# A change to a kernel

A Trainium2 kernel in Tile. Each change is traced through the code before it is run; then its result is given, and at the end why.

## The inputs

From the reference program:

~~~python
D_MODEL = 1024
BATCH = 1
SEQ = 2048
DEPTH = 1
MIX_WIDTH = D_MODEL
ATTN_WIDTH = MIX_WIDTH // 2
HEAD_DIM = 64
N_HEADS = ATTN_WIDTH // HEAD_DIM
SSM_WIDTH = MIX_WIDTH - ATTN_WIDTH
SSM_GROUP = 16
N_SSM_GROUPS = SSM_WIDTH // SSM_GROUP
STATE_DIM = 64
Q_BLOCK = 128
D_FF = ((8 * D_MODEL // 3 + 127) // 128) * 128
CONV_WIDTH = 3
IN_COLS = 3 * ATTN_WIDTH + N_HEADS + SSM_WIDTH
N_MOD = 6
EPS = 1e-6
NEG_INF = -1e30
kernel_name = "fox_s5_hymba_convffn_adaln"
_drawn_inputs = setup_inputs
def setup_inputs(seed: int = 0) -> dict:
    key = jax.random.key(seed)
    ks = jax.random.split(key, 26)
    f32 = jnp.float32
    nrm = lambda k, shp, s: jax.random.normal(k, shp, f32) * s
    L, D, G, P, C = DEPTH, D_MODEL, N_SSM_GROUPS, STATE_DIM, SSM_GROUP
    a_im_base = math.pi * jnp.arange(P, dtype=f32)
    return {
        "x": nrm(ks[0], (BATCH, SEQ, D), 1.0),
        "c": nrm(ks[1], (BATCH, D), 1.0),
        "w_ada": nrm(ks[2], (L, D, N_MOD * D), 0.5 * D ** -0.5),
        "b_ada": nrm(ks[3], (L, N_MOD * D), 0.02),
        "g_mix": 1.0 + nrm(ks[4], (L, D), 0.02),
        "w_in": nrm(ks[5], (L, D, IN_COLS), D ** -0.5),
        "b_fgate": 3.0 + nrm(ks[6], (L, N_HEADS), 0.5),
        "a_re": -0.5 + nrm(ks[7], (L, G, P), 0.01),
        "a_im": a_im_base + nrm(ks[8], (L, G, P), 0.01),
        "log_dt": jax.random.uniform(ks[9], (L, G), f32, math.log(1e-3), math.log(1e-1)),
        "ssm_b_re": nrm(ks[10], (L, G, P, C), (2 * C) ** -0.5),
        "ssm_b_im": nrm(ks[11], (L, G, P, C), (2 * C) ** -0.5),
        "ssm_c_re": nrm(ks[12], (L, G, C, P), (2 * P) ** -0.5),
        "ssm_c_im": nrm(ks[13], (L, G, C, P), (2 * P) ** -0.5),
        "d_skip": nrm(ks[14], (L, G, C), 1.0),
        "w_glu": nrm(ks[15], (L, G, C, C), C ** -0.5),
        "b_glu": nrm(ks[16], (L, G, C), 0.02),
        "g_attn_out": 1.0 + nrm(ks[17], (L, ATTN_WIDTH), 0.02),
        "g_ssm_out": 1.0 + nrm(ks[18], (L, SSM_WIDTH), 0.02),
        "w_out": nrm(ks[19], (L, MIX_WIDTH, D), MIX_WIDTH ** -0.5),
        "g_ffn": 1.0 + nrm(ks[20], (L, D), 0.02),
        "w_up": nrm(ks[21], (L, D, 2 * D_FF), D ** -0.5),
        "conv_w": nrm(ks[22], (L, CONV_WIDTH, D_FF), CONV_WIDTH ** -0.5),
        "conv_b": nrm(ks[23], (L, D_FF), 0.02),
        "w_down": nrm(ks[24], (L, D_FF, D), D_FF ** -0.5),
        "g_final": 1.0 + nrm(ks[25], (D,), 0.02),
    }
def setup_inputs(seed=0):
    import zlib
    import numpy as np
    out = dict(_drawn_inputs(seed))
    spreads = {}
    factors = {'g_mix': 8.0,
     'a_re': 64.0,
     'a_im': 27.464,
     'log_dt': 34.68,
     'ssm_b_re': 37.496,
     'ssm_b_im': 41.488,
     'ssm_c_re': 35.288,
     'ssm_c_im': 40.336,
     'b_glu': 8.0,
     'g_attn_out': 25.982,
     'g_ssm_out': 24.509,
     'g_ffn': 8.0,
     'conv_b': 23.362,
     'g_final': 7.878}
    for name, (base, spread) in spreads.items():
        noise = np.random.default_rng([zlib.crc32(name.encode()), seed]).standard_normal(out[name].shape)
        drawn = base * np.exp(spread * noise) if base else spread * noise
        out[name] = __import__('jax').numpy.asarray(drawn.astype(out[name].dtype))
    for name, factor in factors.items():
        out[name] = (out[name] * factor).astype(out[name].dtype)
    return out
~~~

## The kernel

This version passes the check below. Parts that the changes do not touch are left out, as marked.

~~~python
import itertools
import math
from contextlib import ExitStack, contextmanager
import numpy as np
import concourse.bass as bass
import concourse.tile as tile
from concourse import mybir
from concourse.masks import make_identity
from concourse._compat import with_exitstack
F32 = mybir.dt.float32
F32R = mybir.dt.float32r
BF16 = mybir.dt.bfloat16
# ... lines 13 to 16 left out
PSUM = bass.MemoryType.PSUM
DRAM = bass.MemoryType.DRAM
P = 128
S = 2048
D = 1024
KT = D // P
NB = 4
TB = S // NB
H = 8
NG = 32
NPAIR = NG // 2
DFF = 2816
# ... lines 29 to 35 left out
XB = 6
OPD = 0
RT = 1
# ... lines 39 to 56 left out
    for cc, (c0, n) in enumerate(((1024, 256), (1280, 256), (1536, 264), (1800, 256))):
# ... lines 58 to 60 left out
class Weights:
# ... lines 62 to 93 left out
    def get_kept(self, off, n):
# ... lines 95 to 104 left out
        self.nc.scalar.copy(hi[:, :n], raw[:, :n])
        return hi, lo
@with_exitstack
def hybrid_layer(ctx, tc, x, c_t, w_ada, b_col, gains, w_flat, bf_row, a_re, a_im, log_dt,
                 sb_re, sb_im, sc_re, sc_im, dskip, glu, bglu, conv, out):
    nc = tc.nc
    V, A, G, T, Q = nc.vector, nc.scalar, nc.gpsimd, nc.tensor, nc.sync
    const = ctx.enter_context(tc.tile_pool(name="const", bufs=1))
    wpool = ctx.enter_context(tc.tile_pool(name="w", bufs=2))
    small = ctx.enter_context(tc.tile_pool(name="small", bufs=4))
# ... lines 115 to 130 left out
    ones = const.tile([P, 1], F32, name="ones")
    G.memset(ones, 1.0)
# ... lines 133 to 146 left out
    bcol = const.tile([P, 48], F32, name="bcol")
    Q.dma_start(bcol, b_col)
    ct = const.tile([P, 8], F32, name="ct")
    Q.dma_start(ct, c_t)
    mod = {k: const.tile([P, 8], F32, name=f"mod_{k}") for k in ("gm", "sm", "tm", "gf", "sf", "tf")}
    ss_att = const.tile([P, 4 * NB], F32, name="ss_att")
    r_x = ct
# ... lines 154 to 164 left out
        V.tensor_scalar(out=i, in0=v.bitcast(I32), scalar1=1, scalar2=None, op0=ALU.logical_shift_right)
        V.tensor_scalar(out=i, in0=i, scalar1=-1.0, scalar2=RSQRT_MAGIC, op0=ALU.mult, op1=ALU.add)
# ... lines 167 to 175 left out
    sil = const.tile([P, 8], F32, name="sil")
    A.activation(sil, ct, AF.Tanh, scale=0.5)
    V.tensor_scalar(out=sil, in0=sil, scalar1=1.0, scalar2=0.5, op0=ALU.add, op1=ALU.mult)
    V.tensor_tensor(out=sil, in0=sil, in1=ct, op=ALU.mult)
    def dt(name, shape):
        return dram.tile(shape, F32, name=name)
    qb_d = [dt(f"qb{b}", [H // 2, 2, P, TB]) for b in range(NB)]
    kb_d = [dt(f"kb{b}", [H // 2, 2, P, TB]) for b in range(NB)]
    cum_d = dt("cum", [2, H, S])
    v_d = [dt(f"v{b}", [4, P, H, 2, 64]) for b in range(NB)]
    u_d = dt("u_d", [S, 512])
    att_d = [dt(f"att{b}", [4, P, TB]) for b in range(NB)]
    ssm_d = [dt(f"ssm{b}", [TB, 512]) for b in range(NB)]
# ... lines 189 to 194 stand in the diff
    vfu_slots, qk_slots, out_slots, up_slots, dn_slots = [], [], [], [], []
    for _, n, _, kn in _in_slots():
        vfu_slots.append((off, n * kn, n)); off += P * n * kn
    for _ in range(8):
        qk_slots.append((off, 1024)); off += P * 1024
    for _ in range(8):
        out_slots.append((off, 1024)); off += P * 1024
# ... lines 202 to 208 left out
    def opened(stack, name, **kw):
        return stack.enter_context(tc.tile_pool(name=name, reuse_waits="tile", **kw))
# ... lines 211 to 214 left out
    vq_psum = opened(vqp_ctx, "vq_ps", bufs=1, space=PSUM, side="right")
    in_ctx = ExitStack()
    qs_psum = in_ctx.enter_context(tc.tile_pool(name="qs_ps", bufs=1, space=PSUM))
    in_ps = in_ctx.enter_context(tc.tile_pool(name="in_ps", bufs=1, space=PSUM))
    xp = in_ctx.enter_context(tc.tile_pool(name="x", bufs=3))
    st = in_ctx.enter_context(tc.tile_pool(name="stage", bufs=2))
    def proj_ps():
        return in_ps.tile([P, 512], F32, name="proj_ps", tag="proj", bufs=4)
    def misc_ps():
        return in_ps.tile([P, 512], F32, name="misc_ps", tag="misc", bufs=1)
    def prep_ps():
        return in_ps.tile([P, 512], F32, name="prep_ps", tag="prep", bufs=1)
    def vq_ps():
        return vq_psum.tile([P, 512], F32, name="vq_ps", tag="vq", bufs=1)
    def pair_ps(pool):
        n = itertools.count()
        return lambda: vq_ps() if next(n) % 2 else pool.tile([P, 512], F32, name="qs_ps", tag="qs", bufs=1)
# ... lines 232 to 248 left out
    def ada_first(between):
        ps_fns = (vq_ps, lambda: qs_psum.tile([P, TB], F32, name="ada_ps", tag="qs", bufs=1))
        for hf in range(2):
            cols, js = slice(hf * TB, (hf + 1) * TB), slice(hf * 4, hf * 4 + 4)
            ps = ps_fns[hf]()
            for k in range(KT):
                nm = "h_lo" if hf == 0 else "h_hi"
                wt = hp.tile([P, TB], F32, name="wada", tag=nm, bufs=9)
                Q.dma_start(wt, w_ada[1, k, :, cols])
                T.matmul(ps[0:1, :], lhsT=sil[:, k : k + 1], rhs=wt, start=(k == 0), stop=(k == KT - 1))
            between(hf)
            row = ap_.tile([P, D], F32, name="ada_acc", tag="ada_acc", bufs=2)[:, 0:TB]
            A.copy(row[0:1, :], ps[0:1, :])
            pc = prep_ps()
            for j in range(4):
                T.matmul(pc[:, j : j + 1], lhsT=row[0:1, j * P : (j + 1) * P], rhs=ones[0:1, 0:1], start=True, stop=True)
            gm = mod["gm"][:, js]
            V.tensor_tensor(out=gm, in0=pc[:, 0:4], in1=bcol[:, 8 + hf * 4 : 12 + hf * 4], op=ALU.add)
            V.scalar_tensor_tensor(out=gm, in0=gm, scalar=1.0, in1=gain[:, js], op0=ALU.add, op1=ALU.mult)
    def ada_acc(sec, E):
        acc = ap_.tile([P, D], F32, name="ada_acc", tag="ada_acc", bufs=2)
        for k in range(KT):
            wt = xp.tile([P, D], F32, name="wada", tag="xt", bufs=XB)
            Q.dma_start(wt, w_ada[sec, k])
            if k == 0:
                E.tensor_scalar(out=acc, in0=wt, scalar1=sil[:, 0:1], scalar2=None, op0=ALU.mult)
            else:
                E.scalar_tensor_tensor(out=acc, in0=wt, scalar=sil[:, k : k + 1], in1=acc, op0=ALU.mult, op1=ALU.add)
        return acc
    def ada_col(acc, ps_fn, sec, dst, j0=0, n=8):
        ps = ps_fn()
        for j in range(n):
            T.matmul(ps[:, j : j + 1], lhsT=acc[:, j * P : (j + 1) * P], rhs=ones[:, 0:1], start=True, stop=True)
        c0 = sec * 8 + j0
        V.tensor_tensor(out=dst, in0=ps[:, 0:n], in1=bcol[:, c0 : c0 + n], op=ALU.add)
    def fold_gain(dst, g0):
        V.scalar_tensor_tensor(out=dst, in0=dst, scalar=1.0, in1=gain[:, g0 : g0 + 8], op0=ALU.add, op1=ALU.mult)
    sq_pool = [xp]
    def sum_squares(acc, first, src, cols, eng, tmp=None):
        if first:
            A.activation(acc[:, cols], src, AF.Square)
        else:
            sq = sq_pool[-1].tile([P, TB], F32, name="sq", tag="sq", bufs=2)[:, cols] if tmp is None else tmp
            A.activation(sq, src, AF.Square)
            eng.tensor_tensor(out=acc[:, cols], in0=acc[:, cols], in1=sq, op=ALU.add)
    def sq_acc():
        return sq_pool[-1].tile([P, TB], F32, name="sq_acc", tag="sq_acc", bufs=2)
    def token_sums(ps, acc, s0, n):
        for i in range(n):
            T.matmul(ps[:, i : i + 1], lhsT=acc[:, (s0 + i) * P : (s0 + i + 1) * P], rhs=ones[:, 0:1],
                     start=True, stop=True)
    def over_channels(ps, r, n):
        for i in range(n):
            T.transpose(ps[:, i * P : (i + 1) * P], r[:, i : i + 1].broadcast_to([P, P]), ident)
    def norm_sums(acc, ps_fn, late=False):
        ps = ps_fn()
        token_sums(ps, acc, 0, 4)
        return rsqrt_mean(ps[:, 0:4], 4, D, late)
    def norm_factor(acc, ps_fn, direct=False, late=False):
        return spread(norm_sums(acc, ps_fn, late), ps_fn, direct)
    def spread(r, ps_fn, direct=False):
        ps = ps_fn()
        over_channels(ps, r, 4)
        if direct:
            return ps
        rt = sq_pool[-1].tile([P, TB], F32, name="rt", tag="rt", bufs=RT)
        A.copy(rt, ps)
        return rt
    def h_parts():
        return [hp.tile([P, TB], F32R, name=f"h_{nm}", tag=f"h_{nm}", bufs=9) for nm in ("hi", "lo")]
    def split_h(f, shift=None, parts=None):
        hi, lo = parts or h_parts()
        if shift is None:
            A.copy(hi, f)
            V.tensor_tensor(out=lo, in0=f, in1=hi.bitcast(F32), op=ALU.subtract)
        else:
            A.activation(hi, f, AF.Identity, bias=shift)
            V.scalar_tensor_tensor(out=lo, in0=f, scalar=shift, in1=hi.bitcast(F32), op0=ALU.add, op1=ALU.subtract)
# ... lines 327 to 329 left out
    def modulate(rows, rt, scale, shift, keep=None):
        res = []
        for k in range(KT):
            f = h_f()
            V.scalar_tensor_tensor(out=f, in0=rows[k // 2][:, k % 2], scalar=scale[:, k : k + 1], in1=rt,
                                   op0=ALU.mult, op1=ALU.mult)
            if keep is not None:
                Q.dma_start(keep[k], f)
            res.append(split_h(f, shift[:, k : k + 1]))
        return res
    def load_x(b):
        rows, acc = [], sq_acc()
        for j in range(4):
            xt = xp.tile([P, 2, TB], F32, name="xt", tag="xt", bufs=XB)
            Q.dma_start(xt, x[b, j])
# ... lines 345 to 354 stand in the diff
        for k in range(KT):
            hi, lo = h_parts()
            f, sc = rows[k // 2][:, k % 2], mod["gm"][:, k : k + 1]
            A.activation(hi, f, AF.Copy, scale=sc)
            V.scalar_tensor_tensor(out=lo, in0=f, scalar=sc, in1=hi.bitcast(F32), op0=ALU.mult, op1=ALU.subtract)
            res.append((hi, lo))
        return res
    sm_hl = [st.tile([P, 8], F32R, name=f"sm_{nm}", bufs=1) for nm in ("hi", "lo")]
    bf2 = st.tile([P, H], F32, name="bf2", bufs=1)
    cmask = st.tile([P, 16], F32, name="cmask", bufs=1)
    V.reduce_max(out=cmask, in_=ident.rearrange("k (r c) -> k c r", r=8), axis=AX.X)
    def u_shifts(wu):
        A.copy(sm_hl[0], mod["sm"])
        V.tensor_tensor(out=sm_hl[1], in0=mod["sm"], in1=sm_hl[0].bitcast(F32), op=ALU.subtract)
        for cc in (2, 3):
# ... lines 370 to 372 left out
            for k in range(KT):
                wh, wl = (t[:, (k % 4) * n : (k % 4 + 1) * n] for t in sl[k // 4])
                lh, ll = (t[:, k : k + 1].broadcast_to([P, P]) for t in sm_hl)
                for j, (lt, rt) in enumerate(((lh, wh), (lh, wl), (ll, wh))):
                    T.matmul(ps[:, 0:n], lhsT=lt, rhs=rt, start=(k == 0 and j == 0), stop=(k == KT - 1 and j == 2))
            c0 = 8 if cc == 2 else 0
            if cc == 2:
                V.tensor_tensor(out=bf2, in0=ps[:, 0:8], in1=bf, op=ALU.add)
            t = st.tile([P, 256], F32, name="ust", tag="ust").rearrange("p (g c) -> p g c", c=16)
            V.tensor_tensor(out=t, in0=ps[:, c0 : c0 + 256].rearrange("p (g c) -> p g c", c=16),
                            in1=cmask.unsqueeze(1).broadcast_to([P, 16, 16]), op=ALU.mult)
# ... lines 384 to 392 left out
    def token_rows(pss, h, s0, sl, n):
        for k in range(KT):
            hi, lo = h[k]
            wh, wl = sl[k // 4]
            c0 = (k % 4) * n
            for i, ps in enumerate(pss):
                ts = slice((s0 + i) * P, (s0 + i + 1) * P)
                lh, ll = hi[:, ts], lo[:, ts]
                for j, (lt, rt) in enumerate(((lh, wh), (lh, wl), (ll, wh))):
# ... lines 402 to 408 stand in the diff
            pss = [proj_ps() for _ in range(4)] if (b, cc) in ((2, 2),) else [None] * 4
            if pss[0] is not None:
                token_rows(pss, h, 0, sl, n)
            for s, ps in enumerate(pss):
                if ps is None:
                    ps = proj_ps()
# ... lines 415 to 424 stand in the diff
                copy(ust, ps[:, c0 : c0 + 256])
                t0 = b * TB + s * P
                Q.dma_start(u_d[t0 : t0 + P, (cc - 2) * 256 : (cc - 1) * 256], ust)
        return h
    def proj_qkv(b, h, vq_ps, hook=None, each=iter(())):
        def qk(ms):
            ws = [weights.get(*qk_slots[m]) for m in ms]
            pss = [vq_ps() for _ in ms]
            for k in range(KT):
                hi, lo = h[k]
                for (wh, wl), ps in zip(ws, pss):
                    a, bb = wh[:, k * P : (k + 1) * P], wl[:, k * P : (k + 1) * P]
                    for i, (lt, rt) in enumerate(((a, hi), (a, lo), (bb, hi))):
                        mark[0] = T.matmul(ps, lhsT=lt, rhs=rt, start=(k == 0 and i == 0), stop=(k == KT - 1 and i == 2))
            for m, ps in zip(ms, pss):
# ... lines 440 to 442 left out
                A.activation(hi, ps, AF.Copy, scale=sc)
# ... lines 444 to 454 left out
        for cc in range(2):
            sl = [weights.get(*vfu_slots[cc * 2 + kh][:2]) for kh in range(2)]
            for s in range(4):
                ps = vq_ps()
# ... lines 459 to 461 left out
                A.copy(vst[:, :, 0, :], pv)
# ... lines 463 to 473 left out
        V.tensor_scalar(out=xx, in0=src, scalar1=88.0, scalar2=-170.0, op0=ALU.min, op1=ALU.max)
        V.tensor_scalar(out=n, in0=xx, scalar1=LOG2E, scalar2=MAGIC, op0=ALU.mult, op1=ALU.add)
        V.tensor_scalar(out=n, in0=n, scalar1=MAGIC, scalar2=None, op0=ALU.subtract)
        V.scalar_tensor_tensor(out=r, in0=n, scalar=-LN2_HI, in1=xx, op0=ALU.mult, op1=ALU.add)
        V.scalar_tensor_tensor(out=r, in0=n, scalar=-LN2_LO, in1=r, op0=ALU.mult, op1=ALU.add)
        cs = [1.0 / 5040, 1.0 / 720, 1.0 / 120, 1.0 / 24, 1.0 / 6, 0.5, 1.0]
        V.tensor_scalar(out=p, in0=r, scalar1=cs[0], scalar2=cs[1], op0=ALU.mult, op1=ALU.add)
# ... lines 481 to 483 left out
        V.tensor_tensor(out=p, in0=p, in1=r, op=ALU.mult)
        V.tensor_scalar(out=p, in0=p, scalar1=1.0, scalar2=None, op0=ALU.add)
        V.tensor_scalar(out=e, in0=n, scalar1=0.5, scalar2=MAGIC, op0=ALU.mult, op1=ALU.add)
        V.tensor_scalar(out=e, in0=e, scalar1=MAGIC, scalar2=None, op0=ALU.subtract)
        V.tensor_tensor(out=n, in0=n, in1=e, op=ALU.subtract)
# ... lines 489 to 494 left out
    bf = const.tile([P, H], F32, name="bf")
    Q.dma_start(bf, bf_row)
    f_all = st.tile([P, 16, H], F32, name="f_all", bufs=1)
    def forget():
        shp = [P, P]
        slots = [t[:, i * P : (i + 1) * P] for t in (xp.tile([P, D], F32, name="fg", tag="xt", bufs=XB) for _ in range(2))
                 for i in range(8)]
        def tl(nm, d=F32):
            return slots.pop().bitcast(d) if d != F32 else slots.pop()
        off_m = tl("off_m")
        G.memset(off_m, 1.0)
        ov = off_m.rearrange("p (h t) -> p h t", h=H)
        G.affine_select(out=ov, in_=ov, pattern=[[-16, H], [0, 16]], compare_op=ALU.is_ge, fill=0.0, base=0,
                        channel_multiplier=1)
# ... lines 509 to 517 stand in the diff
        V.reciprocal(out=q, in_=q)
        V.tensor_tensor(out=q, in0=q, in1=e, op=ALU.mult)
        V.tensor_tensor(out=s2, in0=q, in1=q, op=ALU.mult)
        V.tensor_scalar(out=y, in0=s2, scalar1=1.0 / 17, scalar2=1.0 / 15, op0=ALU.mult, op1=ALU.add)
        for m in (13, 11, 9, 7, 5, 3, 1):
            V.tensor_tensor(out=y, in0=y, in1=s2, op=ALU.mult)
            V.tensor_scalar(out=y, in0=y, scalar1=1.0 / m, scalar2=None, op0=ALU.add)
        V.scalar_tensor_tensor(out=y, in0=y, scalar=-2.0, in1=q, op0=ALU.mult, op1=ALU.mult)
        V.scalar_tensor_tensor(out=y, in0=z, scalar=0.0, in1=y, op0=ALU.min, op1=ALU.add)
        ps = misc_ps()
# ... lines 528 to 530 left out
        V.tensor_tensor_scan(out=cum, data0=ones.broadcast_to([P, P]), data1=lf, initial=0.0, op0=ALU.mult, op1=ALU.add)
        ps2 = misc_ps()
# ... lines 533 to 535 left out
        V.tensor_scalar(out=cum, in0=cum, scalar1=offs, scalar2=-1.0, op0=ALU.add, op1=ALU.mult)
        chi, clo = tl("hi", F32R), tl("lo", F32R)
        V.tensor_copy(chi, cum)
        V.tensor_tensor(out=clo, in0=cum, in1=chi.bitcast(F32), op=ALU.subtract)
# ... lines 540 to 545 left out
        V.tensor_scalar(out=n, in0=w, scalar1=2.0 / math.pi, scalar2=MAGIC, op0=ALU.mult, op1=ALU.add)
        V.tensor_scalar(out=n, in0=n, scalar1=MAGIC, scalar2=None, op0=ALU.subtract)
# ... lines 548 to 555 left out
        V.tensor_scalar(out=r, in0=r, scalar1=0.8, scalar2=-0.8, op0=ALU.min, op1=ALU.max)
        V.tensor_tensor(out=r2, in0=r, in1=r, op=ALU.mult)
        V.tensor_scalar(out=sp, in0=r2, scalar1=1.0 / 362880, scalar2=-1.0 / 5040, op0=ALU.mult, op1=ALU.add)
# ... lines 559 to 561 left out
        V.tensor_tensor(out=sp, in0=sp, in1=r, op=ALU.mult)
        V.tensor_scalar(out=cp, in0=r2, scalar1=-1.0 / 3628800, scalar2=1.0 / 40320, op0=ALU.mult, op1=ALU.add)
# ... lines 564 to 566 left out
        V.tensor_scalar(out=q, in0=n, scalar1=0.25, scalar2=MAGIC, op0=ALU.mult, op1=ALU.add)
        V.tensor_scalar(out=q, in0=q, scalar1=MAGIC, scalar2=-4.0, op0=ALU.subtract, op1=ALU.mult)
        V.tensor_tensor(out=q, in0=q, in1=n, op=ALU.add)
        V.tensor_scalar(out=q, in0=q, scalar1=2.0, scalar2=-2.0, op0=ALU.min, op1=ALU.max)
        V.scalar_tensor_tensor(out=t, in0=q, scalar=-1.0, in1=q, op0=ALU.mult, op1=ALU.max)
        V.tensor_scalar(out=n, in0=t, scalar1=-1.0, scalar2=2.0, op0=ALU.mult, op1=ALU.add)
        V.tensor_tensor(out=q, in0=q, in1=n, op=ALU.mult)
        V.tensor_scalar(out=t, in0=t, scalar1=-1.0, scalar2=1.0, op0=ALU.mult, op1=ALU.add)
        V.tensor_tensor(out=sn, in0=q, in1=cp, op=ALU.mult)
        V.tensor_tensor(out=n, in0=t, in1=sp, op=ALU.mult)
        V.tensor_tensor(out=sn, in0=sn, in1=n, op=ALU.add)
        V.tensor_tensor(out=cn, in0=t, in1=cp, op=ALU.mult)
        V.tensor_tensor(out=n, in0=q, in1=sp, op=ALU.mult)
        V.tensor_tensor(out=cn, in0=cn, in1=n, op=ALU.subtract)
# ... lines 581 to 588 left out
    def ssm_tables(pp):
        misc_ps = prep_ps
# ... lines 591 to 607 left out
        V.tensor_tensor(out=zr, in0=ar, in1=dtt, op=ALU.mult)
        V.tensor_tensor(out=zi, in0=ai, in1=dtt, op=ALU.mult)
# ... lines 610 to 616 left out
        V.tensor_tensor(out=lr[:, 1, :], in0=e1, in1=wc, op=ALU.mult)
        V.tensor_tensor(out=li[:, 1, :], in0=e1, in1=ws, op=ALU.mult)
        for m in (1, 2, 4):
            fr = lr[:, m : m + 1, :].broadcast_to([P, m, NPAIR])
            fi = li[:, m : m + 1, :].broadcast_to([P, m, NPAIR])
            cmul(V, lr[:, m + 1 : 2 * m + 1, :], li[:, m + 1 : 2 * m + 1, :], lr[:, 1 : m + 1, :], li[:, 1 : m + 1, :],
                 fr, fi, t8[:, 0:m, :])
        V.tensor_tensor(out=r8, in0=e1, in1=e1, op=ALU.mult)
        V.tensor_tensor(out=r8, in0=r8, in1=r8, op=ALU.mult)
        V.tensor_tensor(out=r8, in0=r8, in1=r8, op=ALU.mult)
        nr, den, fr, fi = tl("nr"), tl("den"), tl("fr"), tl("fi")
        V.tensor_scalar(out=nr, in0=lr[:, 1, :], scalar1=1.0, scalar2=None, op0=ALU.subtract)
        ni = li[:, 1, :]
        V.tensor_tensor(out=den, in0=ar, in1=ar, op=ALU.mult)
        V.tensor_tensor(out=t4, in0=ai, in1=ai, op=ALU.mult)
        V.tensor_tensor(out=den, in0=den, in1=t4, op=ALU.add)
        V.reciprocal(out=den, in_=den)
        V.tensor_tensor(out=fr, in0=nr, in1=ar, op=ALU.mult)
        V.tensor_tensor(out=t4, in0=ni, in1=ai, op=ALU.mult)
        V.tensor_tensor(out=fr, in0=fr, in1=t4, op=ALU.add)
        V.tensor_tensor(out=fr, in0=fr, in1=den, op=ALU.mult)
        V.tensor_tensor(out=fi, in0=ni, in1=ar, op=ALU.mult)
        V.tensor_tensor(out=t4, in0=nr, in1=ai, op=ALU.mult)
        V.tensor_tensor(out=fi, in0=fi, in1=t4, op=ALU.subtract)
        V.tensor_tensor(out=fi, in0=fi, in1=den, op=ALU.mult)
# ... lines 642 to 661 left out
        for j in range(8):
            A.copy(lrr[:, j, :], lr[:, 7 - j, :])
            A.copy(lir[:, j, :], li[:, 7 - j, :])
# ... lines 665 to 667 left out
        for i0, tr_, ti_ in ((3, pl_re, pl_im), (7, ph_re, ph_im)):
            G.memset(tr_[:, :, 0:1], 1.0)
            G.memset(ti_[:, :, 0:1], 0.0)
            for i in range(4):
                m = 1 << i
                shp = [P, NPAIR, m]
                cmul(V, tr_[:, :, m : 2 * m], ti_[:, :, m : 2 * m], tr_[:, :, 0:m], ti_[:, :, 0:m],
                     wr[i + i0].unsqueeze(2).broadcast_to(shp), wi[i + i0].unsqueeze(2).broadcast_to(shp), pt8[:, :, 0:m])
        def batches(marks):
# ... lines 677 to 679 left out
            for q in range(4):
                with tc.issue_after(marks[q].ins):
                    qs = slice(4 * q, 4 * q + 4)
                    td = tab_d[q].rearrange("q p n -> p q n")
                    def powers(t, n):
                        return t.rearrange("p m q -> p q m")[:, qs, :].unsqueeze(3).broadcast_to([P, 4, n, 16])
                    def coef(t, n):
                        return t[:, qs, :].unsqueeze(2).broadcast_to([P, 4, n, 16])
                    rt = tl("rt", [P, 2, 16, 16])
# ... lines 689 to 692 left out
                    cmul(V, e_re, e_im, coef(bbr, 8), coef(bbi, 8), powers(lrr, 8), powers(lir, 8),
                         rt.rearrange("p q a b -> p (q a b)").rearrange("p (q m c) -> p q m c", q=4, m=8))
                    for r0 in range(0, 4, 2):
# ... lines 696 to 698 left out
                        hr_, hi_, lr_, li_ = (t[:, ps_, :].unsqueeze(d).broadcast_to(shp)
                                              for t, d in ((ph_re, 3), (ph_im, 3), (pl_re, 2), (pl_im, 2)))
                        cmul(V, c_t_, s_t_, hr_, hi_, lr_, li_, rt)
                        G.dma_start(td[:, r0 : r0 + 2, 256:512], c_t_.rearrange("p q a b -> p q (a b)"))
                        G.dma_start(td[:, r0 : r0 + 2, 512:768], s_t_.rearrange("p q a b -> p q (a b)"))
                    for half in range(2):
                        ps = misc_ps()
# ... lines 706 to 713 left out
                        V.tensor_tensor(out=dg, in0=ident[0:16, 0:16].unsqueeze(1).broadcast_to([16, 4, 16]),
                                        in1=dsq.unsqueeze(2).broadcast_to([16, 4, 16]), op=ALU.mult)
# ... lines 716 to 719 left out
                    for pr in range(4):
                        wb = tl("wb", [P, 2 * P])
                        ps = misc_ps()
                        for a, e in enumerate((e_re, e_im)):
                            T.transpose(ps[:, a * P : (a + 1) * P], e[:, pr].rearrange("p j c -> p (j c)"), ident)
                        A.copy(wb, ps[:, 0 : 2 * P])
                        Q.dma_start(td[:, pr, 0:256], wb)
                    for a, f in enumerate((f_re, f_im)):
                        c0 = 768 + a * P
                        Q.dma_start(td[:, :, c0 : c0 + P], f[:, :, 1:9, :].rearrange("p q m c -> p q (m c)"))
        return batches
    def ssm(sp, sps):
        hb = sp.tile([P, NG], F32, name="hb", bufs=1)
        Q.dma_start(hb, bglu)
        V.tensor_scalar(out=hb, in0=hb, scalar1=0.5, scalar2=None, op0=ALU.mult)
# ... lines 735 to 737 left out
        def stage_a(p, vin):
# ... lines 739 to 750 left out
            csb = cs.unsqueeze(1).broadcast_to([P, 2, 256])
            snb = sn.unsqueeze(1).broadcast_to([P, 2, 256])
            ps = sps.tile([P, 512], F32, name="in_ps", tag="in", bufs=1)
            c0 = (p % 4) * 32
            for kb in range(2):
                uc = sp.tile([P, 2, 8, 16], F32, name="uc", tag="uc")
                A.copy(uc, vin[kb][:, :, c0 : c0 + 32].rearrange("k j (g c) -> k g j c", g=2))
                for g in range(2):
# ... lines 759 to 767 stand in the diff
                for g in range(2):
                    T.matmul(ss[g * 64 : (g + 1) * 64, a * 256 : (a + 1) * 256], lhsT=wb[:, a, g * 64 : (g + 1) * 64],
                             rhs=ug[:, g, :], start=True, stop=True)
            sv = ss.rearrange("p (a k) -> p a k", a=2)
            m1 = sp.tile([P, 2, 256], F32, name="m1", tag="m1")
            m2 = sp.tile([P, 2, 256], F32, name="m2", tag="m2")
            V.tensor_tensor(out=m1, in0=sv, in1=csb, op=ALU.mult)
# ... lines 775 to 778 left out
            for a in range(2):
                V.tensor_tensor_scan(out=gg[:, a], data0=r8[:, p : p + 1].broadcast_to([P, 256]), data1=m1[:, a],
# ... lines 781 to 787 left out
            return ft, ttg, glt, ug, hs
        def stage_b(p, vout, ft, ttg, glt, ug, hs):
            yp = sps.tile([P, 512], F32, name="y_ps", tag="y", bufs=1)
            for g in range(2):
                yo = yp[:, g * 256 : (g + 1) * 256]
                T.matmul(yo, lhsT=ttg[:, g, :], rhs=ug[:, g, :], start=True, stop=False)
# ... lines 794 to 796 left out
            A.activation(y2, yp, AF.Square, scale=math.sqrt(0.044715))
            V.scalar_tensor_tensor(out=y2, in0=y2, scalar=1.0, in1=yp, op0=ALU.add, op1=ALU.mult)
            A.activation(y2, y2, AF.Tanh, scale=math.sqrt(2.0 / math.pi))
# ... lines 800 to 806 left out
            for g in range(2):
                A.activation(th[:, g * 256 : (g + 1) * 256], gp[:, g * 256 : (g + 1) * 256], AF.Tanh, scale=0.25,
# ... lines 809 to 811 left out
            c0 = (p % 4) * 32
# ... lines 813 to 817 left out
            for kb in range(2):
                A.activation(vout[kb][:, :, c0 : c0 + 32].rearrange("k t (g c) -> k g t c", g=2),
                             pt[:, kb * 256 : (kb + 1) * 256].rearrange("k (g t c) -> k g t c", g=2, t=8), AF.Copy, scale=0.25)
        vin = vout = None
        pend = None
        for p in range(NPAIR + 1):
# ... lines 824 to 833 left out
            if pend is not None:
# ... lines 835 to 838 left out
                if pp_ % 4 == 3:
                    cols = slice((pp_ // 4) * P, (pp_ // 4 + 1) * P)
                    for kb in range(2):
                        for hf in range(2):
                            dst = ssm_d[kb * 2 + hf][:, cols].rearrange("(k j) c -> k j c", j=8)
                            Q.dma_start(dst, vout[kb][hf * 64 : (hf + 1) * 64])
# ... lines 845 to 847 left out
    def att_max(b, h):
# ... lines 849 to 861 left out
        def part(ch, s):
# ... lines 863 to 867 left out
            to = mx[:, s, ch : ch + 1]
            if ch == b:
                sc = ps[:, 0 : (s + 1) * P]
                V.tensor_tensor_reduce(out=sc, in0=sc, in1=mask_q[:, (3 - s) * P :], scale=1.0, scalar=3.0 * NEG,
                                       op0=ALU.add, op1=ALU.max, accum_out=to)
            else:
                V.reduce_max(out=to, in_=ps[:, 0:n], axis=AX.X)
# ... lines 875 to 898 left out
    def att_main(b, h, qa, qb, ka):
        o_ps = att_ps.tile([P, 512], F32, name="o_ps", tag="o", bufs=1)
        acc = [att_pool.tile([P, TB], F32, name=f"acc{j}", tag=f"acc{j}", bufs=1) for j in range(2 if b else 1)]
        state = {"first": True, "held": None, "kb": None, "vt": None, "acc": [False, False]}
        def part(ch, i):
# ... lines 904 to 911 left out
            c0 = min(i * P, 256) if ch == b else 0
# ... lines 913 to 925 left out
            if e0 > c0:
                G.memset(pf[:, c0:e0], 0.0)
            A.activation(pf[:, e0:], ps[:, e0:], AF.Exp)
            A.copy(ph[:, cs], pf[:, cs])
# ... lines 930 to 933 left out
            if not state["acc"][j]:
                eng.tensor_copy(acc[j], pf)
                state["acc"][j] = True
            else:
                eng.tensor_tensor(out=acc[j][:, cs], in0=acc[j][:, cs], in1=pf[:, cs], op=ALU.add)
# ... lines 939 to 945 left out
        def fin():
# ... lines 947 to 955 left out
            A.copy(at[mine], o_ps[other])
            V.tensor_tensor(out=at[mine], in0=o_ps[mine], in1=at[mine], op=ALU.add)
            if b > 0:
                V.tensor_tensor(out=acc[0], in0=acc[0], in1=acc[1], op=ALU.add)
            A.copy(sums[mine], acc[0][other])
            V.tensor_tensor(out=sums[mine], in0=sums[mine], in1=acc[0][mine], op=ALU.add)
# ... lines 962 to 969 left out
            A.copy(rx.rearrange("p (a n) -> p a n", n=64), rd.unsqueeze(2).broadcast_to([P, 8, 64]))
# ... lines 971 to 979 left out
            if h == H - 1:
# ... lines 981 to 989 left out
    def attention(blocks, lead=0):
        heads = [(b, h) for b in blocks for h in range(H)]
# ... lines 992 to 1005 left out
    def ada_late(sec, key):
        late_acc.append((ada_acc(sec, V), sec, key))
    def ada_cols():
        with tc.issue_after(mark[0].ins):
            while late_acc:
                acc, sec, key = late_acc.pop(0)
                ada_col(acc, prep_ps, sec, mod[key])
    def ada_mid(pool, sec, key):
        for hf in range(2):
            acc = pool.tile([P, TB], F32, name="ada_mid", tag="ka2", bufs=1)
            for k in range(KT):
                wt = att_pool.tile([P, TB], F32, name="wada", tag=f"ka{3 + k % 2}", bufs=1)
                Q.dma_start(wt, w_ada[sec, k, :, hf * TB : (hf + 1) * TB])
                sc = sil[:, k : k + 1]
                if k == 0:
                    V.tensor_scalar(out=acc, in0=wt, scalar1=sc, scalar2=None, op0=ALU.mult)
                else:
                    V.scalar_tensor_tensor(out=acc, in0=wt, scalar=sc, in1=acc, op0=ALU.mult, op1=ALU.add)
                if k == KT - 1:
                    ada_col(acc, max_ps, sec, mod[key][:, hf * 4 : hf * 4 + 4], hf * 4, 4)
                yield
    ap_ = in_ctx.enter_context(tc.tile_pool(name="ada", bufs=1))
    with tc.tile_pool(name="prep", bufs=1) as pp, tc.tile_pool(name="wu", bufs=1) as wup:
        wu = []
        def between(hf):
            if hf == 0:
                wu.extend(load_u_weights(wup, vfu_slots[4:5]))
                wu.append(load_x(2))
            else:
                wu.extend(load_u_weights(wup, vfu_slots[5:6]))
        ada_first(between)
        rows0 = wu.pop(1)
        batches = ssm_tables(pp)
        wu += load_u_weights(wup, vfu_slots[6:8])
        marks = []
        for b in (2, 3, 1):
            if b == 1:
                ada_cols()
            h = proj_u(b, rows0 if b == 2 else load_x(b), wu)
            marks.append(mark[0])
            if b == 2:
                ada_late(0, "sm")
        u_shifts(wu)
        batches(marks + marks[-1:])
        rows0 = load_x(0)
        proj_qkv(1, h, pair_ps(qs_psum))
        ada_late(4, "gf")
        h = proj_u(0, rows0, wu)
        ada_late(3, "sf")
        forget()
        ada_cols()
        fold_gain(mod["gf"], 8)
        ada_late(2, "tm")
    proj_qkv(0, h, pair_ps(qs_psum), ada_cols)
# ... lines 1060 to 1071 left out
    qs_ps = pair_ps(qs_last_ps)
    def qs_last():
        return qs_last_ps.tile([P, 512], F32, name="qs_ps", tag="qs", bufs=1)
# ... lines 1075 to 1079 left out
    def row(tag="row"):
        return row_pool[tag].tile([P, 2, TB], F32, name="row", tag="row", bufs=4)
# ... lines 1082 to 1085 left out
    def mix_t(b, tag="row", late_parts=None, ps_fn=None):
# ... lines 1087 to 1095 left out
        rows, ss = [], small.tile([P, 8], F32, name="ss")
        for s in range(4):
            t = row(tag)
# ... lines 1099 to 1102 left out
            rows.append(t)
        res = {}
        rs = rsqrt_mean(ss[:, 0:4], 4, 512)
        for s in range(4):
            f = rows[s][:, 1]
            V.tensor_scalar(out=f, in0=f, scalar1=rs[:, s : s + 1], scalar2=None, op0=ALU.mult)
        for k in range(4):
            ps = ps_fn()
            for s in range(4):
                T.transpose(ps[:, s * P : (s + 1) * P], rows[s][:, 1, k * P : (k + 1) * P], ident)
            f = scratch()
            A.activation(f, ps, AF.Copy, scale=gain[:, 20 + k : 21 + k])
            res[4 + k] = split_h(f, parts=parts(4 + k))
        ra = spread(rsqrt_mean(ss_att[:, 4 * b : 4 * b + 4], 4, 512), ps_fn)
        for k in range(4):
            f = rows[k][:, 0]
# ... lines 1119 to 1121 left out
    def out_proj(b, mt, tag="row", hooks={}):
        xs, acc = [], sq_acc()
        for j in range(4):
            t = row(tag)
            Q.dma_start(t, x[b, j])
            xs.append(t)
        for d in range(8):
# ... lines 1129 to 1131 left out
            for k in (4, 5, 6, 7, 0, 1, 2, 3):
                hi, lo = mt[k]
                a, bb = wh[:, k * P : (k + 1) * P], wl[:, k * P : (k + 1) * P]
                for lt, rt in ((a, hi), (a, lo), (bb, hi)):
                    mark[0] = T.matmul(ps, lhsT=lt, rhs=rt, start=(i == 0), stop=(i == 23))
                    i += 1
            f = xs[d // 2][:, d % 2]
            V.scalar_tensor_tensor(out=f, in0=ps, scalar=mod["tm"][:, d : d + 1], in1=f, op0=ALU.mult, op1=ALU.add)
            if b in x1_d:
                Q.dma_start(x1_d[b][d], f)
            sum_squares(acc, d == 0, f, slice(0, TB), V)
# ... lines 1143 to 1145 left out
        return xs, acc
    def h2_of(b, xs, acc):
        ps_fn = ff_ps if b == 0 else op_ps
        return modulate(xs, norm_factor(acc, ps_fn, True, b == 0), mod["gf"], mod["sf"])
    def up(h2, i):
        pss = []
        for br in range(2):
# ... lines 1153 to 1155 left out
            for k in range(KT):
                hi, lo = h2[k]
                a, bb = wh[:, k * P : (k + 1) * P], wl[:, k * P : (k + 1) * P]
                for lt, rt in ((a, hi), (a, lo), (bb, hi)):
                    filler(ps, lt, rt, n, 23)
# ... lines 1161 to 1168 left out
        V.scalar_tensor_tensor(out=t, in0=gs[:, 1 : TB + 1], scalar=cv[:, i, 1:2], in1=t, op0=ALU.mult, op1=ALU.add)
        V.scalar_tensor_tensor(out=t, in0=gs[:, 2 : TB + 2], scalar=cv[:, i, 2:3], in1=t, op0=ALU.mult, op1=ALU.add)
# ... lines 1171 to 1198 left out
    def finish(b, sq):
        rt = norm_factor(sq, op_ps, late=b == 1)
# ... lines 1201 to 1213 left out
    def up_rows(f1, one):
# ... lines 1215 to 1219 left out
        f2, t1 = [], []
# ... lines 1221 to 1236 left out
    def up_pair(i, ops, ups):
# ... lines 1238 to 1325 left out
        t1 = comb(b12, b11, c13[:, 0])
# ... lines 1327 to 1332 left out
    def down_both(ap, rp, dps, misc):
# ... lines 1334 to 1337 left out
        def w_cols(f0, n, d):
            raw = wpool.tile([P, WSLOT], F32, name="w_raw", tag="w_raw", bufs=2)
            o, c0 = 0, 0
# ... lines 1341 to 1493 left out
        for b in (2, 3):
# ... lines 1495 to 1510 left out
            else:
# ... lines 1512 to 1528 left out
                rows = ap.tile([P, 6 * P], F32, name="rows", tag="s12", bufs=2)
                with tc.high_priority():
                    for p in range(2):
                        finish_last(3, y[3], r[p], p, rows, misc, bank)
    def norm_of(b, yt, sq, misc):
        ps = misc()
        token_sums(ps, sq, 0, 4)
        r = rsqrt_mean(ps[:, 0:4], 4, D, True)
        rt = spread(r, misc, True)
        rb = []
        def norm(ds):
            if not rb:
                rb.append(sq_pool[-1].tile([P, TB], F32, name="rt", tag="rt", bufs=RT))
                A.copy(rb[0], rt)
            for d in ds:
                if d in (1, 3, 5):
                    A.activation(yt[d], yt[d], AF.Copy, scale=gain[:, 24 + d : 25 + d])
                    G.tensor_tensor(out=yt[d], in0=yt[d], in1=rb[0], op=ALU.mult)
                else:
                    V.scalar_tensor_tensor(out=yt[d], in0=yt[d], scalar=gain[:, 24 + d : 25 + d], in1=rt,
# ... lines 1549 to 1552 left out
    def last_factor(yt, sq, p, ps_fn):
# ... lines 1554 to 1557 left out
        for t in (sq, end):
            for i in range(2):
                c = (2 * p + i) * P
                T.matmul(ps[:, i : i + 1], lhsT=t[:, c : c + P], rhs=ones[:, 0:1], start=(t is sq and i == 0),
                         stop=(t is end), skip_group_check=True)
        return rsqrt_mean(ps[:, 0:2], 2, D, True)
    def finish_last(b, yt, r, p, rows, ps_fn, bank):
        ts = slice(p * 256, (p + 1) * 256)
        rt = ra = ps_fn()[:, 0:256]
        over_channels(rt, r, 2)
# ... lines 1568 to 1570 left out
        rb = rows[:, ts]
        rb_copy = A.copy(rb, ra)
        for d in (1, 0, 3, 2, 5, 4, 7, 6):
            o = yt[d][:, ts]
            if d in (0, 2, 4):
                A.activation(o, o, AF.Copy, scale=gain[:, 24 + d : 25 + d])
                G.tensor_tensor(out=o, in0=o, in1=rb, op=ALU.mult)
            else:
                with ExitStack() as late:
                    if d > 5:
                        late.enter_context(tc.issue_after(root_of[0][0].ins))
                    V.scalar_tensor_tensor(out=o, in0=o, scalar=gain[:, 24 + d : 25 + d], in1=rt,
# ... lines 1583 to 1585 left out
    with tc.tile_pool(name="ssm", bufs=2) as sp, tc.tile_pool(name="ssm_ps", bufs=1, space=PSUM) as sps:
# ... lines 1587 to 1592 left out
    fps = opened(ff_ctx, "ffn_ps", bufs=2, space=PSUM)
    row_pool = {"row": opened(rp_ctx, "rows", bufs=4)}
    fp = opened(fp_ctx, "ffn", bufs=2)
    actp = opened(act_ctx, "act", bufs=6)
    sq_pool.append(fp)
    with tc.high_priority():
        mt = mix_t(0)
# ... lines 1600 to 1610 stand in the diff
    sc_extra += [qs_last, vq_ps]
    with tc.high_priority():
        x1, sq1 = out_proj(0, mt)
        yt += [y_tile(d, F32) for d in range(8)]
        h2 = h2_of(0, x1, sq1)
    attention((1, 2, 3), LEAD)
    att_ctx.close()
# ... lines 1618 to 1625 left out
    def block2(step):
        if step == 0:
            ops["r2"] = norm_sums(ops["sq2"], op_ps, True)
        else:
            one = h_rows(ops["x2"], spread(ops["r2"], op_ps, True))
            ops["f1"] = [one(k) for k in range(8)]
    def block3():
        steps = up_rows(ops["f1"], h_rows(xb, spread(ops["r3"], op_ps, True)))
        rows = next(steps)
        for nm in ("b11", "b21"):
            ops[nm] = [split_h(f) for f in rows[nm]]
        next(steps)
        ops["t1"] = [split_h(f, parts=late_pair(late, 14)) for f in rows["t1"]]
        next(steps)
        spare = [f("hh", [P, TB + 2 * (f is vq_a)], F32R)[:, 0:TB] for f in (vq_b, vq_c, vq_a) for _ in range(2)]
        ops["t2"] = [split_h(f, parts=late_pair(late, 14) if k < 3 else spare[0:2]) for k, f in enumerate(rows["t2"])]
        next(steps)
        ops["b22"] = [split_h(rows["b22"][k], parts=spare[2 + 2 * k : 4 + 2 * k] if k < 2 else None) for k in range(3)]
        return steps, rows
    for b in range(2):
        i = 0
        for g, n in enumerate(FFG):
# ... lines 1648 to 1657 left out
            for d in range(8):
# ... lines 1659 to 1667 left out
                if last and d == OPD:
                    with behind():
                        r = norm_sums(sq1 if b == 0 else sqb, op_ps, b == 1)
                if last and d == OPD + 1:
                    with behind():
                        if b == 0:
                            h2 = modulate(x1n, spread(r, op_ps, True), mod["gf"], mod["sf"])
                        else:
                            ops["r3"] = r
                            steps, rows = block3()
# ... lines 1678 to 1686 left out
    with tc.high_priority():
        ops["b22"].append(split_h(rows["b22"][3], parts=late_pair(up, 6)))
# ... lines 1689 to 1691 left out
        ops["t3"] = [split_h(f, parts=new()) for f, new in zip(rows["t3"], free)]
        next(steps)
        ops["t4"] = [split_h(f, parts=[part(fp, 1, f"yt{2 * k + j}") for j in range(2)]) for k, f in enumerate(rows["t4"])]
# ... lines 1695 to 1708 left out
    with ExitStack() as stk:
# ... lines 1710 to 1713 left out
        def misc():
            return dps.tile([P, 512], F32, name="misc_ps", tag="misc", bufs=2)
        down_both(ap, rp, dps, misc)
    hp_ctx.close()
def _layout(inp):
# ... lines 1719 to 1737 left out
    for i in range(NFF):
        for br in range(2):
            c0 = br * DFF + i * P
# ... lines 1741 to 1785 left out
~~~

## The check

Each version is built for the chip and then run in the instruction-level simulator with its race detector on. The run must end, and the outputs must be finite and agree with the reference within bounds. A version can fail by a data race, a semaphore race, a deadlock, NaN or inf, wrong values, a read of memory that it has not written, or a refusal by the build. The simulator fills memory that was never written with NaN and refuses most reads of bytes that still belong to an earlier tile. Tile gives a tile its slot at its first write; tiles of one tag take their slots in the order in which the code first writes them, while other ready work may be reordered; a deadlock over slots is found when the kernel is built.

## Change 1, to the kernel above

~~~diff
--- before.py
+++ after.py
@@ -189,6 +189,7 @@
     tab_d = [dt(f"tab{q}", [4, P, 1024]) for q in range(4)]
     tt_d = [dt(f"tt{q}", [8, P, P]) for q in range(4)]
     x1_d = {b: [dt(f"x1_{b}_{d}", [P, TB]) for d in range(8)] for b in (2, 3)}
+    f_d = dt("f3", [KT, P, TB])
     act_d = {i: dt(f"act{i}", [2, P, 2, TB]) for i in FIRST + LAST}
     op_d = {j: {k: dt(f"op{j}{k}", [P, 2, TB]) for k in KINDS} for js in JOINT for j in js}
     off = 0
@@ -345,10 +346,9 @@
             rows.append(xt)
             for a in range(2):
                 sum_squares(acc, j == 0 and a == 0, xt[:, a], slice(0, TB), V)
-        if b < 2:
+        if b != 2:
             return rows, norm_factor(acc, misc_ps)
-        r = norm_sums(acc, misc_ps)
-        V.tensor_copy(r_x[:, (b - 2) * 4 : (b - 1) * 4], r)
+        V.tensor_copy(r_x[:, 0:4], norm_sums(acc, misc_ps))
         return rows, None
     def scaled(rows):
         res = []
@@ -402,7 +402,7 @@
                     mark[0] = T.matmul(ps[:, 0:n], lhsT=lt, rhs=rt[:, c0 : c0 + n], start=(k == 0 and j == 0),
                              stop=(k == KT - 1 and j == 2))
     def proj_u(b, rows, wu):
-        h = modulate(*rows, mod["gm"], mod["sm"]) if b < 2 else scaled(rows[0])
+        h = modulate(*rows, mod["gm"], mod["sm"], f_d if b == 3 else None) if b != 2 else scaled(rows[0])
         for cc in (2, 3):
             n = vfu_slots[cc * 2][2]
             sl = wu[(cc - 2) * 2 : (cc - 2) * 2 + 2]
@@ -415,10 +415,10 @@
                     token_rows([ps], h, s, sl, n)
                 c0 = 8 if cc == 2 else 0
                 def copy(o, i):
-                    if b < 2:
+                    if b != 2:
                         A.copy(o, i)
                     else:
-                        A.activation(o, i, AF.Copy, scale=r_x[:, (b - 2) * 4 + s : (b - 2) * 4 + s + 1])
+                        A.activation(o, i, AF.Copy, scale=r_x[:, s : s + 1])
                 if cc == 2:
                     copy(f_all[:, b * 4 + s, :], ps[:, 0:8])
                 ust = st.tile([P, 256], F32, name="ust", tag="ust")
@@ -509,9 +509,9 @@
         G.affine_select(out=off_m, in_=off_m, pattern=[[1, P]], compare_op=ALU.is_ge, fill=0.0, base=-1,
                         channel_multiplier=-1)
         z, az, q, s2, y = tl("z"), tl("az"), tl("q"), tl("s2"), tl("y")
-        for t0, shift in ((0, bf), (8, bf2)):
-            V.tensor_tensor(out=z.rearrange("p (h t) -> p t h", h=H)[:, t0 : t0 + 8], in0=f_all[:, t0 : t0 + 8],
-                            in1=shift.unsqueeze(1).broadcast_to([P, 8, H]), op=ALU.add)
+        for t0, t1, shift in ((0, 8, bf), (8, 12, bf2), (12, 16, bf)):
+            V.tensor_tensor(out=z.rearrange("p (h t) -> p t h", h=H)[:, t0:t1], in0=f_all[:, t0:t1],
+                            in1=shift.unsqueeze(1).broadcast_to([P, t1 - t0, H]), op=ALU.add)
         V.scalar_tensor_tensor(out=az, in0=z, scalar=-1.0, in1=z, op0=ALU.mult, op1=ALU.min)
         e = exp_acc(None, az, shp, "fx", tl)
         V.tensor_scalar(out=q, in0=e, scalar1=2.0, scalar2=None, op0=ALU.add)
@@ -759,9 +759,9 @@
                     T.transpose(ps[:, g * 256 + kb * P : g * 256 + (kb + 1) * P],
                                 uc[:, g].rearrange("k j c -> k (j c)"), ident)
             ug = sp.tile([P, 2, 256], F32, name="ug", tag="ug")
-            A.copy(ug[:, :, 0:P], ps.rearrange("p (g k) -> p g k", g=2)[:, :, 0:P])
+            A.copy(ug.rearrange("p g k -> p (g k)"), ps)
             for g in range(2):
-                A.activation(ug[:, g, P:], ps[:, g * 256 + P : (g + 1) * 256], AF.Identity,
+                A.activation(ug[:, g, P : P + 64], ug[:, g, P : P + 64], AF.Identity,
                              bias=u_shift[:, 2 * p + g : 2 * p + g + 1])
             ss = sps.tile([P, 512], F32, name="ss_ps", tag="in", bufs=1)
             for a in range(2):
@@ -1600,11 +1600,12 @@
     mid = itertools.chain(*(ada_mid(att_pool, sec, key) for sec, key in ((5, 'tf'),)))
     for b in (2, 3):
         h = []
-        rt = spread(r_x[:, (b - 2) * 4 : (b - 1) * 4], qs_ps, True)
+        rt = spread(r_x[:, 0:4], qs_ps, True) if b == 2 else None
         for k in range(KT):
             f = h_f()
-            Q.dma_start(f, x[b, k // 2][:, k % 2])
-            V.scalar_tensor_tensor(out=f, in0=f, scalar=mod["gm"][:, k : k + 1], in1=rt, op0=ALU.mult, op1=ALU.mult)
+            Q.dma_start(f, x[b, k // 2][:, k % 2] if b == 2 else f_d[k])
+            if b == 2:
+                V.scalar_tensor_tensor(out=f, in0=f, scalar=mod["gm"][:, k : k + 1], in1=rt, op0=ALU.mult, op1=ALU.mult)
             h.append(split_h(f, mod["sm"][:, k : k + 1]))
         proj_qkv(b, h, qs_ps, each=mid)
     ka_t.append(itertools.cycle(ka_all + aug_tiles(att_pool, "ka", 3, 2) + aug_tiles(fp, "kx", 1)))
~~~

### Trace

1. The hunks, in order.
- Hunk 1 adds `f_d`, a DRAM tile `f3` of shape [8, 128, 512] in F32.
- Hunk 2 (`load_x`) sends block 3 through `norm_factor(acc, misc_ps)`, using PSUM tag `misc` and SBUF tag `rt`. Only block 2 now writes `r_x[:, 0:4]`.
- Hunk 3 (`proj_u`) makes block 3 call `modulate` with `mod["gm"]`, `mod["sm"]` and `keep=f_d`. Block 2 stays on `scaled`.
- Hunk 4 gives block 3 a plain PSUM copy. Block 2 scales by `r_x[:, s : s + 1]`.
- Hunk 5 (`forget`) covers token tiles 0..7 with `bf`, 8..11 with `bf2` and 12..15 with `bf`.
- Hunk 6 (`stage_a`) copies all 512 columns of `ps` into `ug`, then shifts 64 columns per group in place.
- Hunk 7 makes the later block 3 loop load `f_d[k]` and skip `spread` and the scaling.

2. `f_d`. The writer is `Q.dma_start(keep[k], f)` in `modulate`, for k = 0..7, when b == 3. `keep[k]` is [128, 512] and `f` is a block tile of `TB` = 512 columns, so the shapes agree. The reader is `Q.dma_start(f, ... else f_d[k])`, traced much later. All eight slices are written, under the same handle. The stored value is x·gm·rt, before the shift, because `split_h` puts its outputs in `hi` and `lo` and leaves `f` alone. The later `split_h(f, mod["sm"][:, k : k + 1])` then adds the shift once. Tile tracks the DRAM tile's read after write. This closes.

3. `load_x(3)`. `norm_sums` takes one `misc` tile and `spread` takes the next, with one slot. `rsqrt_mean(ps[:, 0:4], ...)` has read the first before `over_channels` writes the second, and the values pass through `r`, so there is no circular hold. `A.copy(rt, ps)` fills `rt` (`RT` = 1). Its next tile comes in `load_x(1)`, which is traced after `proj_u(3, ...)` has issued every reader of the old one. This closes.

4. `r_x`. It is `ct`, [128, 8]. The last reader of `ct` printed is the multiply into `sil`, which is traced before `load_x(2)` writes columns 0:4. With b == 2, s = 0..3 reads columns 0..3, and `spread(r_x[:, 0:4], ...)` reads the same columns. No remaining printed line reads columns 4:8 as block 3's factors. This closes.

5. The operands of block 3's `modulate`. The call is `modulate(*rows, mod["gm"], mod["sm"], f_d ...)`, and it reaches `split_h(f, shift[:, k : k + 1])`. Two reads follow: `A.activation(hi, f, AF.Identity, bias=shift)` and `V.scalar_tensor_tensor(out=lo, in0=f, scalar=shift, ...)`. Question: who has written `mod["gm"]` and `mod["sm"]` by then?
- `mod["gm"]` is written in `ada_first`, halves 0:4 and 4:8, by `V.tensor_tensor(out=gm, ...)`. That comes before the block loop, so it is good.
- `mod["sm"]` is created by `const.tile([P, 8], F32, name=f"mod_{k}")`, which writes nothing. Its only printed writer is `ada_col(acc, prep_ps, sec, mod[key])` inside `ada_cols`, for the entry appended by `ada_late(0, "sm")`.

6. The loop `for b in (2, 3, 1)` by hand.
- Trip b = 2: the condition `b == 1` is false. `proj_u(2, rows0, wu)` uses `scaled`, which reads only `mod["gm"]`. Then `ada_late(0, "sm")` runs. It calls `ada_acc(0, V)`, accumulating [128, 1024] into an `ada_acc` tile, and appends (acc, 0, "sm") to `late_acc`. `mod["sm"]` is still unwritten.
- Trip b = 3: `b == 1` is false, so `ada_cols()` is not called. `proj_u(3, load_x(3), wu)` now takes the `modulate` branch. At k = 0 the ScalarE bias reads `mod["sm"][:, 0:1]`. The pending entry is still in `late_acc`.
- Trip b = 1: `ada_cols()` runs now, pops the entry and writes `mod["sm"]` by `V.tensor_tensor(out=dst, in0=ps[:, 0:n], ...)`. Block 1's `modulate` follows it.
So the first read of `mod["sm"]` is traced one trip before its first write.

7. Could something on the path of trip 3 write it unseen? The bodies of `load_x`, `proj_u`, `modulate` and `split_h` are printed apart from small gaps. The gap at lines 327 to 329 lies at `h_f`, which returns the scratch tile. `ada_late` only appends. `ada_cols` appears in print after `proj_u(3)`, and `hook=ada_cols` belongs to a later `proj_qkv(0, ...)`. In the version before, `u_shifts(wu)`, traced after the loop, supplied the shift for blocks 2 and 3, so those blocks had no need of `mod["sm"]` during the projection.

8. Could reordering save it? Tile takes dependencies from the order of the code, so a read traced before the write makes the write wait for the read. In addition, `ada_cols` runs under `tc.issue_after(mark[0].ins)`. At that point `mark[0]` is block 3's last `T.matmul`, and that matmul needs block 3's `hi` and `lo`, which need the bias. The TensorE matmuls of `ada_col` are therefore queued behind block 3's projection. The column write cannot precede the read on any schedule. The suspicion holds: bytes of `mod_sm` are read before any instruction has written them.

9. Hunk 4 and hunk 5. `A.copy(o, i)` reads PSUM and writes SBUF, which ScalarE may do. In `forget`, `z` is sliced 0:8, 8:12, 12:16, with widths 8, 4, 4 matching `t1 - t0`. `f_all[:, b * 4 + s]` puts block 2 in 8..11 and block 3 in 12..15. `bf` is loaded before `forget`. Block 2 alone needs the shifted bias `bf2`. The indices close.

10. Hunk 6. `ug` is [128, 2, 256], so `"p g k -> p (g k)"` gives 512 columns, matching `ps` at one bank. Columns 128..255 of a group come from kb = 1, 8 tokens per column, so they hold tokens 1024..2047. Block 2 is tokens 1024..1535, which is columns 128..191, exactly `P : P + 64`. The in-place activation reads what the preceding `A.copy` wrote; both are ScalarE, and Tile orders that read after write. This closes.

11. Hunk 7. With b == 3, `rt` is None, and its only use stands under `if b == 2`, so nothing dereferences it. By that point `mod["sm"]` has been written. This closes.

12. Weighing. The indices, shapes and the DRAM round trip hold. The one fault is in hunk 3: block 3 consumes `mod["sm"]` in its projection while `ada_cols()` still waits for trip b == 1. It is met on every schedule, early in the kernel. Since the tile has no write before this read, it has no slot given by a write when read, and at best its bytes are the NaN fill. The forecast is a read of never-written memory; NaN in `hi`, `lo` and the outputs would be the later consequence if that read were let through.

Verdict before the run: it reads memory that it has not written, or goes out of bounds (chance of passing: 3 in 100).

### Result

The version read memory that it had not written, or went out of bounds.

~~~text
RuntimeError: Attempt to read data for sbuf tensor mod_sm_98 (id: 17) accessed memory that's uninitialized
~~~

## Trying a fix

Steps 5 to 8 of the trace found this fault. The tensor `mod_sm_98` is `mod["sm"]`; block 3's `modulate` reads it in trip b == 3, before `ada_cols()` in trip b == 1 writes it. The repair must flush the pending entry before `proj_u(3, ...)`, so the condition moves to b == 3.

~~~diff
--- before.py
+++ after.py
@@ -1040,5 +1040,5 @@
         marks = []
         for b in (2, 3, 1):
-            if b == 1:
+            if b == 3:
                 ada_cols()
             h = proj_u(b, rows0 if b == 2 else load_x(b), wu)
~~~

`ada_late(0, "sm")` has appended its entry at the end of trip 2, so `ada_cols()` now writes all eight columns before block 3 reads them, and block 1 finds them written too. Its matmuls queue behind block 2's last matmul, which needs no `mod["sm"]`. It takes one `prep` tile, as before, and no new space. The remaining risks are a tile cycle around the earlier `prep` use or something in left-out lines, such as `h_f`; both look small. Chance of passing: 86 in 100.

The patched version passed the check.

The run confirms that `ada_cols()` in trip b == 3 fills `mod["sm"]` in time, and that the `prep` tile causes no deadlock; the patched version was not run on a chip. The patch cures the fault and keeps all of the change. The column sums can no longer wait until after block 3's projection, because that projection now reads their result.

## Why change 1 failed

The deciding rule is the check's: no read of memory that no instruction has written. Tile takes the order of a read and a write from the code, so it cannot move a later write ahead of the read. In the kernel before, `scaled` spared blocks 2 and 3 this read, and `ada_cols()` preceded block 1.

A chip would be harmed: by the code, block 3's u and forget projections would take whatever bytes the tile held as the shift (not run).

The trace in hindsight. The forecast was right. Steps 5, 6 and 8 decided it, and they hold. The message shows that no left-out line had written the bytes read, which settles step 7's doubt. It does not say which of the two reads in `split_h` raised it; the ScalarE bias is likely. Step 12's NaN in the outputs was not seen, since the read was refused first. Step 3 rests on the left-out body of `rsqrt_mean` for its reading of the sums. The trace named no second fault, and the patched version passes with the `f_d`, `r_x`, `forget` and `ug` lines unchanged, though no run tested those hunks alone.

To carry over. When a change moves one loop trip onto a path that reads a table filled lazily, run the trips in their actual order and find the instruction that writes the table, not the call that merely queues it.
